# A change to a kernel

A Trainium2 kernel in raw Bass. Each change is traced through the code before it is run; then its result is given, and at the end why.

## The inputs

From the reference program:

~~~python
D_MODEL = 1024
BATCH = 1
SEQ = 512
DEPTH = 1
CHUNK = 64
RET_HEADS = 4
RET_QK_DIM = 256
RET_V_DIM = 256
RET_QK = RET_HEADS * RET_QK_DIM
RET_V = RET_HEADS * RET_V_DIM
POOL_WINDOWS = (2, 4, 8, 16)
POOL_GROUPS = 4
POOL_GROUP_DIM = 256
POOL_WIDTH = POOL_GROUPS * POOL_GROUP_DIM
N_BRANCH = 2
IN_WIDTH = 2 * RET_QK + 2 * RET_V + POOL_WIDTH + N_BRANCH * D_MODEL
D_FF = 2816
ROPE_BASE = 10000.0
NORM_EPS = 1e-6
FFN_RES_WEIGHT = 0.5
D_MIX = D_MODEL
D_CONV = D_MIX // 2
CONV_GROUPS = 8
CONV_GROUP_DIM = D_CONV // CONV_GROUPS
CONV_WIDTH = 3
GDN_HEADS = 4
GDN_HEAD_DIM = (D_MIX - D_CONV) // GDN_HEADS
GDN_WIDTH = GDN_HEADS * GDN_HEAD_DIM
GDN_CONV_WIDTH = 4
GDN_CHUNK = 64
D_IN_PROJ = 3 * D_CONV + 4 * GDN_WIDTH + 2 * GDN_HEADS
_drawn_inputs = setup_inputs
def setup_inputs(seed=0):
    out = dict(first_inputs(seed))
    for name, value in second_inputs(seed + 1).items():
        if name != "x":
            out[name + "_2"] = value
    return out
def setup_inputs(seed=0):
    import zlib
    import numpy as np
    out = dict(_drawn_inputs(seed))
    spreads = {}
    factors = {'norm_ffn1': 3.792,
     'norm_mix': 2.679,
     'gate_bias': 8.0,
     'pool_scale': 4.948,
     'norm_ffn2': 5.662,
     'gdn_dt_bias_2': 64.0,
     'gdn_out_norm_2': 3.844,
     'ffn2_norm_2': 3.477,
     'gdn_A_log_2': 8.0}
    for name, (base, spread) in spreads.items():
        noise = np.random.default_rng([zlib.crc32(name.encode()), seed]).standard_normal(out[name].shape)
        drawn = base * np.exp(spread * noise) if base else spread * noise
        out[name] = __import__('jax').numpy.asarray(drawn.astype(out[name].dtype))
    for name, factor in factors.items():
        out[name] = (out[name] * factor).astype(out[name].dtype)
    return out
~~~

## The kernel

This version passes the check below. Parts that the changes do not touch are left out, as marked.

~~~python
from contextlib import ExitStack
import numpy as np
import concourse.bass as bass
from concourse import mybir
F32 = mybir.dt.float32
F32R = mybir.dt.float32r
ALU = mybir.AluOpType
ACT = mybir.ActivationFunctionType
P = 128
S = 512
D = 1024
KD = D // P
# ... lines 13 to 21 left out
HI_SLOTS = 4
# ... lines 23 to 25 left out
TILES = 8
NPLAIN = (2, 1, 1, 2)
PRE = ((), (0, 1, 2), (0, 1, 2), ())
# ... lines 29 to 74 left out
RAW, LO, LOADS, LOADED, FREED = {}, {}, [], {}, {}
_free = {slot: -1 for slot in range(BUFFERS)}
_times = {slot: 0 for slot in range(BUFFERS)}
def _take(name, load, slots=BUFFERS):
# ... lines 79 to 85 left out
    after, _free[slot] = _free[slot], NB
# ... lines 87 to 126 left out
ONCE = ("rows", "kk", "qk", "turnl", "turna", "ks", "qs", "vn", "su", "av", "turno", "kn", "ka", "lb", "qsum", "turnk", "turnv",
        "csum", "chi", "clo", "sqq", "kc", "ve", "exp", "lt", "at", "ya", "yb", "vnc", "oq", "osq", "ort", "oh", "csq", "crt",
# ... lines 129 to 168 left out
RING = {job: int(bank) for job, bank in zip([job for job in PE_ORDER if job[0] in BANKED and job not in
                                             [("ab", (part,)) for part in range(1, 4)]], BANKS)}
VEC = {}
NV = 0
# ... lines 173 to 198 left out
def build(nc, weights, x_t, vectors, const0, const1, const2, out):
    with ExitStack() as ctx:
# ... lines 201 to 211 left out
        at = 0
        h, at = sbuf_at("h", at, [KD, S])
        x_hi, at = sbuf_at("x_hi", at, [KD, S], F32R)
        x_lo, at = sbuf_at("x_lo", at, [KD, S], F32R)
        wide = 4 * TILES * P
        w_at = [at + i * wide for i in range(4)]
        at += 4 * wide
        w_hi, at = sbuf_at("w_hi", at, [HI_SLOTS, TILES * P], F32R)
        square_r, _ = sbuf_at("square_r", at, [2, S], F32R)
        square, at = sbuf_at("square", at, [2, S])
        sumsq, at = sbuf_at("sumsq", at, [S])
        root, at = sbuf_at("root", at, [8])
        inv, at = sbuf_at("inv", at, [8])
        rstd, at = sbuf_at("rstd", at, [S])
        vec, at = sbuf_at("vec", at, [NV])
        cst, at = sbuf_at("cst", at, [NC0])
        rtok, at = sbuf_at("rtok", at, [8])
        w_ab, at = sbuf_at("w_ab", at, [KD, 16], F32R)
        ones_r, at = sbuf_at("ones_r", at, [P], F32R)
        gain3, at = sbuf_at("gain3", at, [KD])
        arena = (at + 2047) // 2048 * 2048
# ... lines 233 to 243 left out
        xm_f, _ = sbuf_at("xm_f", a, [KD // 2, 4, S // 2])
# ... lines 245 to 264 left out
        p_raw, b = sbuf_at("p_raw", a, [2, PADP + S])
# ... lines 266 to 343 left out
        x_mixed = sem("x_mixed")
# ... lines 345 to 363 left out
        sq_summed = sem("sq_summed")
# ... lines 365 to 486 left out
        for name in (["norm0", "norm1"] + [f"ret{i}" for i in range(HEADS)] + ["norm2", "norm3", "norm3b",
# ... lines 488 to 490 left out
        for name in (["norm0", "norm1"] + [f"ret{i}" for i in range(HEADS)] + ["norm2", "norm3b", "norm3", "norm4",
# ... lines 492 to 494 left out
        for name in (["norm0", "norm1"] + [f"ret{i}" for i in range(HEADS)] + ["norm2", "norm3", "norm3b", "norm4",
# ... lines 496 to 509 left out
        def _(sp):
            def load(i):
                slot, after = LOADS[i]
                if after >= 0:
                    sp.wait_ge(block_done, after + 1)
# ... lines 515 to 535 left out
        def _(pe):
# ... lines 537 to 546 left out
            def dense(n, a, hi, lo, middle=None, tiles=None, at=3, later=None):
                take_block(n)
                take_bank(a)
                for k in range(KD):
                    if tiles:
                        pe.wait_ge(tiles, k + 1)
                    last = product(n, k, acc[a % 4][:, :], hi[:, k, :], lo[:, k, :], k == 0, k == KD - 1)
                    if k == at and middle:
                        middle()
                    if k == 4 and later:
                        later()
                last.then_inc(block_done, 1)
# ... lines 559 to 569 left out
            def split_sum(name, pair=None):
                pair = square_r if pair is None else pair
                if SPLIT[name] == 0:
                    pe.wait_ge(rounded, 1)
                pe.wait_ge(sum_lo, SPLIT[name] + 1)
                if SUM[name]:
                    pe.wait_ge(rooted, SUM[name])
                if name == "ret0":
                    pe.wait_ge(tok_copied, 1)
                if name == "norm5":
                    pe.wait_ge(factors, FACTOR["e_q"])
                pe.matmul(sums[:, :], ones_r[:, :], pair[:, 1, :], start=True, stop=False)
                pe.matmul(sums[:, :], ones_r[:, :], pair[:, 0, :], start=False, stop=True).then_inc(summed, 1)
# ... lines 583 to 587 left out
            def operands(i, k):
                even, odd = 2 * k, 2 * k + 1
                if i == P1:
                    return x_hi[:, even, t1], x_lo[:, even, t1]
                if i == P2:
                    return x_hi[:, odd, t1], x_lo[:, odd, t1]
                if i == P3:
                    return x_hi[:, odd, t2], x_lo[:, odd, t2]
# ... lines 596 to 631 left out
            def plain_first(f, n, a):
                r = FFN_NORM[f]
                for k in range(KD):
# ... lines 635 to 640 left out
                    last = product(n, k, acc[0], x_hi[:, k, :], x_lo[:, k, :], k == 0, k == KD - 1)
                last.then_inc(block_done, 1)
                dense(n + 1, a + 1, x_hi, x_lo, middle=(lambda: split_sum(f"norm{r}")) if f else None,
                      at={1: 2, 2: 1, 3: 4}.get(f, 0))
                def second_sum():
                    if f == 0:
                        split_sum("norm0")
                    if f == 2:
                        pe.wait_ge(h_chain, 1)
                        split_sum("norm3b", square2_r)
                dense(n + 2, a + 2, x_hi, x_lo, middle=second_sum, at=0 if f else 3)
                dense(n + 3, a + 3, x_hi, x_lo)
# ... lines 653 to 676 left out
            def ffn(f):
                for p in range(2):
                    drain = OUT0[f"ffn{f}_in{p}"]
                    for i, (d, n0, plain) in enumerate(doubles(f, p)):
                        if plain and i == 0:
                            plain_first(f, n0, drain)
                        elif plain:
                            for b in range(4):
                                dense(n0 + b, drain + b, x_hi, x_lo)
# ... lines 686 to 689 left out
            def last_sum(t):
                if t == 0:
                    pe.wait_ge(rooted, SUM["norm5"] + 1)
                    pe.wait_ge(sq_summed, 7 * KD - 1)
# ... lines 694 to 723 left out
            def gated_mix(phase, hi, lo):
                first, out0 = FIRST[phase], OUT0[phase]
                for j, (kind, m) in enumerate(GATED):
                    if kind == "gate":
                        if phase == "ret_up" and m == 0:
                            tail = f"ret{HEADS - 1}"
                            dense(first, out0, x_hi, x_lo, middle=lambda: split_sum(tail), at=4)
                        else:
                            dense(first + j, out0 + j, x_hi, x_lo)
                    else:
                        if m == 0 and phase == "pool_up":
                            pe.wait_ge(drained, OUT0["pool_mix"] + 8)
                        dense(first + j, out0 + j, hi, lo, tiles=mix_done if m == 0 and phase == "ret_up" else None)
            emptied = {}
            ring = [acc[2], acc[3]] + mixb
            def take(job, semaphore, value):
                at = RING[job]
                if at in emptied:
                    pe.wait_ge(*emptied[at])
                elif at < 2:
                    pe.wait_ge(drained, OUT0["gdn"])
                emptied[at] = (semaphore, value)
                return ring[at]
            def piece(i):
# ... lines 748 to 751 left out
                if j < MIX2:
                    o, kk, last_kk = j, k, KD - 1
                    hi, lo = x_hi[:, k, :], x_lo[:, k, :]
# ... lines 755 to 768 left out
            def norm_four(i):
                split_sum("norm4")
            def token_four(i):
                token_turn("norm4")
            def ab(part):
# ... lines 774 to 778 left out
                for k in (2 * part, 2 * part + 1):
                    pe.matmul(bank[0:16, :], w_ab[:, k, :], x_hi[:, k, :], start=k == 0, stop=False)
                    last = pe.matmul(bank[0:16, :], w_ab[:, k, :], x_lo[:, k, :], start=False, stop=k == KD - 1)
# ... lines 782 to 898 left out
                for hd in range(HEADS):
                    last = pe.matmul(bank[:, hd * P:(hd + 1) * P], chunk(y_inv_t, c)[:, hd, :], v_tk[:, c, hd, :],
                                     start=True, stop=True)
                last.then_inc(vn_done, 1)
            def state_update(c):
                bank = take(("su", (c,)), state_done, c + 1)
                pe.wait_ge(vn_copied, c + 1)
                pe.wait_ge(k_dec, c + 1)
                for hd in range(HEADS):
                    last = pe.matmul(bank[:, hd * P:(hd + 1) * P], k_tk[:, c, hd, :], v_tk[:, c, hd, :],
                                     start=True, stop=True)
                last.then_inc(su_done, 1)
            def values_out(c):
                bank = take(("av", (c,)), o_done, c + 1)
                pe.wait_ge(vn_copied, c + 1)
                pe.wait_ge(at_copied, c + 1)
                for hd in range(HEADS):
                    last = pe.matmul(bank[:, hd * P:(hd + 1) * P], chunk(decay_a, c)[:, hd, :], v_tk[:, c, hd, :],
                                     start=True, stop=True)
                last.then_inc(o_sum_done, 1)
            def turn_o(c):
                bank = take(("turno", (c,)), o_gated, c + 1)
                pe.wait_ge(o_normed, c + 1)
                turn(bank, level_mp, c).then_inc(o_turned, 1)
            def conv_sum(i):
                bank = take(("csum", (i,)), c_mean, i + 1)
                pe.wait_ge(c_rest, i + 1)
                pe.wait_ge(group_done, 1)
                pe.matmul(bank[:, :], group_r[:, :], c_gate_r[:, i % 2, :], start=True, stop=False)
                pe.matmul(bank[:, :], group_r[:, :], square_r[:, i % 2, :], start=False, stop=True).then_inc(spread, 1)
            stages = dict(d=piece, norm=norm_four, tok=token_four, ab=ab, turnab=turn_ab, cum=cum, qsum=q_sum,
                          turnk=turn_k, turnv=turn_v, rows=rows, kk=key_products, qk=query_products, turnl=turn_l,
                          turna=turn_a, turnx=turn_x, first=first, second=second, ks=key_state, qs=query_state,
                          vn=new_values, su=state_update, av=values_out, turno=turn_o, csum=conv_sum)
            pe.wait_ge(cleared, 1)
            for i in range(IDLE):
                pe.matmul(sums[:, :], f_gate[:, 0, 0:P], f_gate[:, 1, :], start=True, stop=True)
            ffn(0)
            n, a = FIRST["pool_in"], OUT0["pool_in"]
            for k in range(KD):
                pe.wait_ge(x_done, KD + k + 1)
                if k == 0:
                    take_block(n)
# ... lines 942 to 950 stand in the diff
                n, a = FIRST[("v", "v2")[half]], OUT0[("v", "v2")[half]]
                for part in range(4):
                    b = n + part
                    take_block(b)
                    for kk in range(2):
                        k = 2 * part + kk
                        w = slice(kk * S, (kk + 1) * S)
                        for t in range(NT):
                            x = slice(t * P, (t + 1) * P)
                            if k == 0:
                                take_bank(a + t)
                            pe.matmul(acc[t][:, :], x_hi[:, k, x], w_hi[:, b % HI_SLOTS, w], start=k == 0, stop=False)
                            pe.matmul(acc[t][:, :], x_lo[:, k, x], w_hi[:, b % HI_SLOTS, w], start=False, stop=False)
                            last = pe.matmul(acc[t][:, :], x_hi[:, k, x], w_lo[LO[b]][:, w], start=False,
                                             stop=k == KD - 1)
                            if k == KD - 1 and t < NT - 1:
                                last.then_inc(v_bank, 1)
                    last.then_inc(block_done, 1)
            values(0)
            for j in range(4):
                dense(FIRST["pool_in2"] + j, OUT0["pool_in2"] + j, x_hi, x_lo)
            values(1)
            n, a = FIRST["pool_mix"], OUT0["pool_mix"]
            for g in range(4):
                pe.wait_ge(pooled_done, 2 * g + 2)
                take_block(n + g)
                for m in range(2):
                    take_bank(a + 2 * g + m)
                    for k in range(2):
                        last = product(n + g, 2 * k + m, acc[(a + 2 * g + m) % 4][:, :],
                                       pooled_hi[:, 2 * g + k, :], pooled_lo[:, 2 * g + k, :], k == 0, k == 1)
                last.then_inc(block_done, 1)
            gated_mix("pool_up", mix_hi, mix_lo)
            n, a = FIRST["heads"], OUT0["heads"]
            for hd in range(HEADS):
                b, o = n + 6 * hd, a + 6 * hd
                for j in range(2):
                    dense(b + j, o + j, x_hi, x_lo)
                if hd:
                    split_sum(f"ret{hd - 1}")
                for j in range(2, 5):
                    dense(b + j, o + j, x_hi, x_lo)
                def scores(i):
# ... lines 994 to 1008 left out
                dense(b + 5, o + 5, x_hi, x_lo, middle=early_scores, later=later_scores, at=0)
# ... lines 1010 to 1057 left out
        def _(act):
# ... lines 1059 to 1074 left out
            def square_of(r, m):
                i = KD * r + m
                if i >= 2:
                    act.wait_ge(sq_summed, i - 1)
# ... lines 1079 to 1086 left out
            def early_round(f, m):
                if m and m % 2 == 0 and m // 2 - 1 in PRE[f]:
                    round_mixed(f, m // 2 - 1)
            def residual(r, m, ready):
# ... lines 1091 to 1095 left out
                act.activation(x_hi[:, m, :], h[:, m, :], ACT.Copy, scale=gain_of(r, m)).then_inc(x_hi_done, 1)
# ... lines 1097 to 1103 left out
            def last_tile():
                m = KD - 1
                act.wait_ge(sq_summed, 7 * KD - 2)
# ... lines 1107 to 1129 left out
            def round_norm(r):
                round_sum(f"norm{r}", sumsq[:, :], sq_summed, KD * (r + 1))
# ... lines 1132 to 1192 left out
            def ffn(f):
                after = [1, 3, 4, 6][f]
                for p in range(2):
# ... lines 1196 to 1218 left out
                    for u in range(2 * HALVES[p]):
# ... lines 1220 to 1223 left out
                        if p:
                            for m in range(KD):
                                if OUT_END[p][m] // 8 == u:
                                    if after == 6 and m == KD - 1:
                                        last_tile()
                                    else:
                                        residual(after, m, (h_added, 16 * f + 8 + m + 1))
                                        if after == 3:
# ... lines 1232 to 1266 left out
            for i, (begin, end) in enumerate(X_PARTS):
                act.wait_ge(x_loaded[i], 16)
                for m in range(begin, end):
                    act.activation(x_hi[:, m, :], h[:, m, :], ACT.Copy, scale=vcol("norm_ffn1", m)).then_inc(x_hi_done, 1)
# ... lines 1271 to 1274 left out
            for m in range(KD):
                if m >= 4:
                    act.wait_ge(sq_summed, m - 3)
# ... lines 1278 to 1288 left out
            for j in range(16):
                split(n + j + LEAD)
                if j == 0:
                    round_norm(1)
                    take_root("norm1", 1.0 / D, rstd[:, :])
# ... lines 1294 to 1463 left out
            stages = dict(w=split_next, nhi=norm_round, nroot=norm_root, abc=ab_copy, abx=ab_functions,
                          cumx=cum_functions, left=left_exp, grp=group_round, sg=silu, ka=key_diagonal, sqq=square_q, rk=key_root,
                          kc=key_copy, exp=decay_exp, at=scores_turned, vnc=new_copy, tp=first_tap,
# ... lines 1467 to 1472 left out
            def mixed_square(m):
                act.wait_ge(sq_summed, KD * 5 + m - 1)
                act.activation(square[:, m % 2, :], h[:, m, :], ACT.Square).then_inc(sq_done, 1)
            for m in range(KD):
                act.wait_ge(drained, a + m + 1)
                act.activation(x_hi[:, m, :], h[:, m, :], ACT.Copy, scale=vcol("ffn2_norm_2", m)).then_inc(x_hi_done, 1)
# ... lines 1479 to 1488 left out
        def _(dve):
# ... lines 1490 to 1525 left out
                if n + 1 in DOUBLE_AT and DOUBLE_AT[n + 1][1] == P1:
                    weight_sum(DOUBLE_AT[n + 1][0], "s3")
                if n in DOUBLE_AT:
                    d, i = DOUBLE_AT[n]
                    if i in (P1, P2, P7):
                        weight_sum(d, {P1: "s2", P2: "s4", P7: "s1"}[i])
            def prepare(n):
                before(n)
                split(n)
            def mix_tokens(f, j):
                r = FFN_NORM[f]
                even, odd = gain_of(r, 2 * j), gain_of(r, 2 * j + 1)
                dve.wait_ge(b22_done, 4 * f + j + 1)
                dve.scalar_tensor_tensor(xm_f[:, j, U3, :], h[:, 2 * j, t2], even, xm_f[:, j, U3, :], ALU.mult,
                                         ALU.subtract).then_inc(x_mixed, 1)
                dve.tensor_tensor(xm_f[:, j, U1, :], h[:, 2 * j, t1], h[:, 2 * j, t2], ALU.subtract)
                dve.wait_ge(x_mixed, 12 * f + 3 * j + 1)
                dve.scalar_tensor_tensor(xm_f[:, j, T2, :], h[:, 2 * j, t1], even, xm_f[:, j, U3, :], ALU.mult,
                                         ALU.subtract).then_inc(x_mixed, 1)
                dve.wait_ge(x_mixed, 12 * f + 3 * j + 2)
                dve.scalar_tensor_tensor(xm_f[:, j, U4, :], h[:, 2 * j + 1, t1], odd, xm_f[:, j, T2, :], ALU.mult,
                                         ALU.subtract).then_inc(x_mixed, 1)
            def mixed_rest(f, j):
                dve.wait_ge(xm_hi_done, 4 * f + j + 1)
                dve.tensor_tensor(xm_lo[:, j, T2:U1, :], xm_f[:, j, T2:U1, :], xm_hi[:, j, T2:U1, :].bitcast(F32), ALU.subtract)
                dve.scalar_tensor_tensor(xm_lo[:, j, U1, :], xm_f[:, j, U1, :], gain_of(FFN_NORM[f], 2 * j),
                                         xm_hi[:, j, U1, :].bitcast(F32), ALU.mult, ALU.subtract).then_inc(xm_done, 1)
            def add_square(r, m):
                i = KD * r + m
                dve.wait_ge(sq_done, i + 1)
                if m == 0:
                    dve.wait_ge(summed, SUM[f"norm{r}"])
                    dve.tensor_copy(sumsq[:, :], square[:, 0, :]).then_inc(sq_summed, 1)
                else:
                    dve.wait_ge(sq_summed, i)
                    dve.tensor_tensor(sumsq[:, :], sumsq[:, :], square[:, m % 2, :], ALU.add).then_inc(sq_summed, 1)
                if r == 3:
                    dve.wait_ge(sq2_done, m + 1)
                    if m == 0:
                        dve.tensor_copy(sumsq2[:, :], square2[:, 0, :]).then_inc(sq2_summed, 1)
                    else:
                        dve.wait_ge(sq2_summed, m)
                        dve.tensor_tensor(sumsq2[:, :], sumsq2[:, :], square2[:, m % 2, :], ALU.add).then_inc(sq2_summed, 1)
# ... lines 1569 to 1575 stand in the diff
                dve.scalar_tensor_tensor(x_lo[:, m, :], h[:, m, :], gain_of(r, m), x_hi[:, m, :].bitcast(F32),
                                         ALU.mult, ALU.subtract).then_inc(x_done, 1)
            def add_tile(f, p, m):
                out0 = OUT0[f"ffn{f}_out{p}"]
                end, value = tile_end(f, p, m)
                if f == 2 and p == 0:
                    dve.scalar_tensor_tensor(h[:, m, :], h[:, m, :], vcol("norm_final", m), r_one[:, :], ALU.mult,
                                             ALU.mult).then_inc(h_final, 1)
                dve.wait_ge(END[end], value)
                dve.scalar_tensor_tensor(f_tmp[:, m % 2, :], acc[m % 4], 0.5, rstd[:, :], ALU.mult,
                                         ALU.mult).then_inc(drained, 1)
                if f == 2 and p == 0:
                    dve.wait_ge(h_final, m + 1)
                dve.wait_ge(drained, out0 + m + 1)
                dve.tensor_tensor(h[:, m, :], h[:, m, :], f_tmp[:, m % 2, :], ALU.add).then_inc(h_added, 1)
            def rest_sum(name, whole, pair=None):
                pair = square_r if pair is None else pair
                dve.wait_ge(sum_hi, SPLIT[name] + 1)
                dve.tensor_tensor(pair[:, 0, :], whole, pair[:, 1, :].bitcast(F32), ALU.subtract).then_inc(sum_lo, 1)
            def rest_norm(r):
                rest_sum(f"norm{r}", sumsq[:, :])
            def add_ret(hd):
                dve.wait_ge(ret_copied, 2 * hd + 2)
                dve.tensor_tensor(square[:, 0, :], square[:, 0, :], square[:, 1, :], ALU.add).then_inc(ret_normed, 1)
            def rest_ret(hd):
                dve.wait_ge(ret_normed, 3 * hd + 1)
                rest_sum(f"ret{hd}", square[:, 0, :])
            def last_tile():
                m, a = KD - 1, OUT0["ffn3_out1"] + KD - 1
                def evacuate_half(t):
                    half = slice(t * S // 2, (t + 1) * S // 2)
                    dve.wait_ge(tail_pe, TAIL_PE["done", t])
                    step(dve.scalar_tensor_tensor(f_tmp[:, m % 2, half], acc[(a + t) % 4][:, half], 0.5, rstd[:, half],
                                                  ALU.mult, ALU.mult))
                    dve.tensor_tensor(h[:, m, half], h[:, m, half], f_tmp[:, m % 2, half], ALU.add).then_inc(tail_dve, 1)
                def inverse(t):
                    dve.wait_ge(tail_act, TAIL_ACT["root", t])
                    dve.reciprocal(inv[:, 2 * t:2 * t + 2], root[:, 2 * t:2 * t + 2]).then_inc(tail_dve, 1)
                def scaled(t, tiles):
                    half = slice(t * S // 2, (t + 1) * S // 2)
                    dve.wait_ge(tail_pe, TAIL_PE["spread", t])
                    for i in tiles:
                        dve.wait_ge(y_scaled, i + 1 if i < m else KD + t)
# ... lines 1619 to 1656 left out
            def plain_first(f, d, n0, a):
# ... lines 1658 to 1670 left out
                if f:
                    mixed_rest(f, 0)
                else:
                    mix_tokens(f, 0)
                gate_plain(d, n0 + 2, a, 1)
                mix_tokens(f, 2 if f else 1)
                prepare(n0 + 5)
                mixed_rest(f, 1 if f else 0)
                up_plain(d, n0 + 3, a, 1)
            def plain_next(f, d, n0, a):
                prepare(n0 + 2)
                mix_tokens(f, 3 if f else 2)
                gate_plain(d, n0, a, 0)
                hidden_rest(d - 1)
                prepare(n0 + 3)
                mixed_rest(f, 2 if f else 1)
                if f == 0:
                    mix_tokens(f, 3)
                up_plain(d, n0 + 1, a, 0)
                prepare(n0 + 4)
                gate_plain(d, n0 + 2, a, 1)
                mixed_rest(f, 3 if f else 2)
                prepare(n0 + 5)
                up_plain(d, n0 + 3, a, 1)
                if f == 0:
                    mixed_rest(f, 3)
            def plain_only(f, d, n0, a):
                r = FFN_NORM[f]
                mix_tokens(f, 3)
                rest_norm(r)
                if f == 2:
                    rest_sum("norm3b", sumsq2[:, :], square2_r)
                prepare(n0 + 2)
                if f == 2:
                    chained_mean()
                prepare(n0 + 3)
                if f == 2:
                    chained_sum()
                before(n0 + 4)
                if f != 2:
                    split(n0 + 4)
                invert_root("norm3b" if f == 2 else f"norm{r}", rstd[:, :])
                gate_plain(d, n0, a, 0)
# ... lines 1714 to 1720 stand in the diff
                up_plain(d, n0 + 3, a, 1)
            def ffn(f):
                after = [1, 3, 4, 6][f]
                for p in range(2):
                    for i, (d, n0, plain) in enumerate(doubles(f, p)):
                        a = OUT0[f"ffn{f}_in{p}"] + 4 * i
                        if plain:
                            (plain_next if i else plain_first if NPLAIN[f] == 2 else plain_only)(f, d, n0, a)
                            continue
                        before(n0 + P2)
                        if i and d - 1 in SEVEN:
                            hidden(d - 1)
                        split(n0 + P2)
                        prepare(n0 + P7)
                        if d - 1 in SEVEN:
                            dve.wait_ge(hid_done, HID_COUNT[d - 1] - 1)
                        dve.wait_ge(f_acted, 2 * d + 1)
                        dve.wait_ge(block_done, n0 + P6 + 1)
                        dve.tensor_tensor(f_gate[:, :, t2], r_b, f_s[:, :, :], ALU.subtract).then_inc(quad, 1)
                        prepare(n0 + P5)
                        dve.wait_ge(block_done, n0 + P2 + 1)
                        dve.tensor_tensor(f_gate[:, :, t1], r_a, rstd[:, :].unsqueeze(1).to_broadcast([P, 2, S])[:, :, t1],
                                          ALU.mult).then_inc(quad, 1)
                        prepare(n0 + P4)
                        dve.wait_ge(block_done, n0 + P7 + 1)
                        dve.tensor_tensor(f_up[:, :, t2], r_b, f_s[:, :, :], ALU.subtract).then_inc(quad, 1)
                        if i:
                            hidden_rest(d - 1)
                        prepare(n0 + P3)
                        dve.wait_ge(block_done, n0 + P5 + 1)
                        dve.wait_ge(quad, made(d, "u3"))
                        dve.tensor_tensor(f_up[:, :, t2], f_up[:, :, t2], r_c, ALU.subtract).then_inc(quad, 1)
                        prepare(n0 + 7)
                        dve.wait_ge(block_done, n0 + P4 + 1)
                        dve.tensor_tensor(f_up[:, :, t1], r_b, f_s[:, :, :], ALU.subtract).then_inc(quad, 1)
                        prepare(n0 + 8)
                        dve.wait_ge(block_done, n0 + P3 + 1)
                        dve.wait_ge(quad, made(d, "u2"))
                        dve.tensor_tensor(f_gate[:, :, t2], r_c, f_gate[:, :, t2], ALU.subtract).then_inc(quad, 1)
                        dve.wait_ge(quad, made(d, "c12"))
                        dve.tensor_tensor(f_gate[:, :, t2], f_gate[:, :, t2],
                                          rstd[:, :].unsqueeze(1).to_broadcast([P, 2, S])[:, :, t2],
                                          ALU.mult).then_inc(quad, 1)
                    first = FIRST[f"ffn{f}_out{p}"]
                    for u in range(2 * HALVES[p]):
                        prepare(first + u + LEAD)
                        if u == 0:
                            hidden(d)
                        if u == 1:
                            hidden_rest(d)
                            if f == 2 and p == 0:
                                invert_root("norm3", r_one[:, :])
                        for m in range(KD):
                            if OUT_END[p][m] // 8 != u:
                                continue
                            if f == 3 and p == 1 and m == KD - 1:
                                last_tile()
                                continue
                            add_tile(f, p, m)
                            if p and after != 6:
# ... lines 1781 to 1788 stand in the diff
                    if phase == "ret_up" and j == 0:
                        add_ret(HEADS - 1)
                        rest_ret(HEADS - 1)
                    split(first + j + LEAD)
                    if phase == "ret_up" and j == 0:
                        ret_tail_inverse(HEADS - 1)
                    dve.wait_ge(block_done, first + j + 1)
                    bank = acc[(out0 + j) % 4][:, :]
                    if kind == "gate":
                        if sig0 + m >= 2:
                            dve.wait_ge(m_sig_done, sig0 + m - 1)
                        if phase == "ret_up" and m < 2:
                            dve.wait_ge(g_ready, 2 * HEADS)
                        dve.tensor_tensor(m_tmp[:, m % 2, :], bank, rstd[:, :], ALU.mult).then_inc(drained, 1)
                        if phase == "ret_up" and m == 0:
                            ret_tail_norm(HEADS - 1)
                            ret_tail_split(HEADS - 1)
                        continue
                    dve.wait_ge(m_sig_done, sig0 + m + 1)
                    if phase == "pool_up":
                        dve.tensor_tensor(merged1[:, m, :], bank, m_sig[:, m % 2, :], ALU.mult).then_inc(drained, 1)
                    else:
                        dve.tensor_tensor(m_tmp[:, m % 2, :], bank, m_sig[:, m % 2, :], ALU.mult).then_inc(drained, 1)
                        dve.wait_ge(drained, out0 + j + 1)
                        dve.tensor_tensor(merged1[:, m, :], merged1[:, m, :], m_tmp[:, m % 2, :],
                                          ALU.add).then_inc(merged_sum, 1)
                        dve.wait_ge(merged_hi_done, m + 1)
                        dve.tensor_tensor(merged_lo[:, m, :], merged1[:, m, :], merged_hi[:, m, :].bitcast(F32),
                                          ALU.subtract).then_inc(merged_done, 1)
            def ret_tail_inverse(hd):
                invert_root(f"ret{hd}", sumsq[:, :])
            def ret_tail_norm(hd):
                for e in range(2):
                    dve.tensor_tensor(r_raw[:, e, :], r_raw[:, e, :], sumsq[:, :], ALU.mult).then_inc(ret_normed, 1)
            def ret_tail_split(hd):
                for e in range(2):
                    j = 2 * hd + e
                    dve.wait_ge(mix_hi_done, KD + j + 1)
                    dve.tensor_tensor(mix_lo[:, j, :], r_raw[:, e, :], mix_hi[:, j, :].bitcast(F32),
                                      ALU.subtract).then_inc(mix_done, 1)
            dve.memset(f_gate[:, :, :], 0.0).then_inc(cleared, 1)
            dve.wait_ge(w_split_begun, 1)
# ... lines 1831 to 1841 left out
            for m in range(KD):
                dve.wait_ge(sq_done, m + 1)
                pair = square if m % 4 < 2 else square2
                if m == 0:
                    dve.tensor_copy(sumsq[:, :], pair[:, 0, :]).then_inc(sq_summed, 1)
                else:
                    dve.wait_ge(sq_summed, m)
                    dve.tensor_tensor(sumsq[:, :], sumsq[:, :], pair[:, m % 2, :], ALU.add).then_inc(sq_summed, 1)
# ... lines 1850 to 1857 left out
            for b in range(16):
# ... lines 1859 to 1861 left out
                if b == 0:
                    rest_norm(1)
                    split(n + 1 + LEAD)
                    invert_root("norm1", rstd[:, :])
# ... lines 1866 to 1943 left out
            for m in range(KD):
# ... lines 1945 to 1949 left out
                add_square(2, m)
# ... lines 1951 to 2208 left out
                dve.wait_ge(c_normed, 2 * i + 1)
                dve.scalar_tensor_tensor(c_y[:, i % 2, :], c_y[:, i % 2, :], vcol("conv_out_norm_2", i),
                                         c_gate[:, i % 2, :], ALU.mult, ALU.mult).then_inc(c_normed, 1)
            def conv_lo(i):
                dve.wait_ge(c_hi, i + 1)
                for lane in range(LANES):
                    dve.wait_ge(y_step[lane], LEVELS + 1)
                    dve.wait_ge(x_copied[lane], LEVELS)
                dve.tensor_tensor(final_lo[:, 3 - i, :], c_y[:, i % 2, :], final_hi[:, i, :].bitcast(F32),
                                  ALU.subtract).then_inc(c_split, 1)
            stages = dict(w=split_next, nlo=norm_rest, ninv=norm_inverse, nsq=norm_square, tinv=four_token_inverse, abi=ab_inputs, logd=log_decay, left=left,
                          nk=key_scale, eq=query_eps, ev=evacuate, taps=taps, mg=merge, rows=rows, ld=lower, kn=diagonal, lb=lower_scale, la=scores,
                          yi=first_inverse, ysub=next_inverse, ve=value_scale, r=read_state, st=new_state, oa=out_add,
                          om=out_mean, on=out_norm, og=out_gate, ol=out_lo, ct=conv_taps, clo=conv_rest, cmean=conv_mean,
                          cinv=conv_inverse, cn=conv_norm, cl=conv_lo, pm=level, lt=pair_lower, xr=inverse_side, ya=inverse_even, yb=inverse_odd)
            dve.wait_ge(zeroed, 2)
            for stage, args in DVE_ORDER:
                stages[stage](*args)
            n, a = FIRST["mix2_out"], OUT0["mix2_out"]
            for m in range(KD):
                if m % 2 == 0:
                    dve.wait_ge(half_done, 4 + m // 2 + 1)
                else:
                    dve.wait_ge(block_done, n + m // 2 + 1)
                dve.tensor_tensor(h[:, m, :], acc[(a + m) % 4][:, :], h[:, m, :], ALU.add).then_inc(drained, 1)
                if m:
                    rest_of(5, m - 1)
                if m % 2 == 0 and m < KD - 2:
                    prepare(n + m // 2 + LEAD)
            rest_of(5, KD - 1)
            prepare(n + 3 + LEAD)
            ffn(3)
        @block.gpsimd
        def _(pool):
            step = counter(pool, pool_step)
            def add_square(r, m):
                i = KD * r + m
                pool.wait_ge(sq_done, i + 1)
                if m == 0:
                    if r:
                        pool.wait_ge(summed, SUM[f"norm{r}"] if r < 6 else len(SUM))
                    pool.tensor_copy(sumsq[:, :], square[:, 0, :]).then_inc(sq_summed, 1)
                else:
# ... lines 2252 to 2261 stand in the diff
                        pool.wait_ge(tail_act, TAIL_ACT["copy", t])
                        for m in POOL_LAST:
                            pool.wait_ge(y_scaled, m + 1)
                            pool.tensor_tensor(h[:, m, half], h[:, m, half], rstd[:, half], ALU.mult).then_inc(h_final, 1)
            ffn(0)
            pool.memset(p_raw[:, :, 0:PADP], 0.0)
            pool.memset(p_sum[:, :, 0:PADP], 0.0).then_inc(zeroed, 1)
            pool.wait_ge(summed, SUM["norm1"] + 1)
            pool.dma_start(k1c[:, :], const1).then_inc(k1_loaded, 16)
            pool.wait_ge(zeroed, 1)
            for j in range(8):
                g, u = j // 2, j % 2
                pool.wait_ge(drained, OUT0[("pool_in", "pool_in2")[j // 4]] + j % 4 + 1)
                src, width, to = p_raw[:, u, :], 1, 0
                while width < POOL[g]:
                    step(pool.tensor_tensor(p_sum[:, to, PADP:], src[:, PADP:], src[:, PADP - width:PADP + S - width],
                                            ALU.add))
                    src, width, to = p_sum[:, to, :], 2 * width, 1 - to
                if j >= 2:
                    pool.wait_ge(pooled_done, j - 1)
                step(pool.tensor_scalar(p_out[:, u, :], src[:, PADP:], 1.0 / POOL[g], None, ALU.mult))
                step(pool.tensor_tensor(p_out[:, u, 0:PADP], src[:, PADP:2 * PADP],
                                        cst[:, C_EDGE + g * PADP:C_EDGE + (g + 1) * PADP], ALU.mult))
                pool.tensor_tensor(p_out[:, u, :], p_out[:, u, :], p_raw[:, u, PADP:],
                                   ALU.subtract).then_inc(pool_out_done, 1)
            a = OUT0["heads"]
            def ret_gate(hd):
                for e in range(2):
                    pool.wait_ge(ret_normed, 3 * hd + e + 2)
                    pool.tensor_tensor(r_raw[:, e, :], r_raw[:, e, :], silu_g[:, e, :], ALU.mult).then_inc(ret_gated, 1)
            for hd in range(HEADS):
                o = a + 6 * hd
                for pair in range(2):
                    pool.wait_ge(drained, o + 2 * pair + 1)
                    pool.tensor_tensor(qk[:, 2 * pair, :], rot[:, 0, :], rot[:, 1, :], ALU.subtract).then_inc(rotated, 1)
                    pool.wait_ge(drained, o + 2 * pair + 2)
                    pool.tensor_tensor(qk[:, 2 * pair + 1, :], rot[:, 2, :], rot[:, 3, :], ALU.add).then_inc(rotated, 1)
                if hd:
                    ret_gate(hd - 1)
                for e in range(2):
                    pool.wait_ge(m_sig_done, 8 + 2 * hd + e + 1)
                    pool.tensor_tensor(silu_g[:, e, :], m_tmp[:, e, :], m_sig[:, e, :], ALU.mult).then_inc(g_ready, 1)
            ret_gate(HEADS - 1)
            ffn(1)
            ffn(2)
            pool.memset(c_raw[:, :, 0:4], 0.0).then_inc(zeroed, 1)
            pool.wait_ge(summed, SUM["norm4"] + 1)
            pool.dma_start(k2c[:, :], const2).then_inc(k2_loaded, 16)
            a = OUT0["gdn"]
            def masked_inverse(lane, k):
                pool.wait_ge(y_step[lane], k + 1)
                pool.tensor_tensor(pair_of(pair_y, lane), pair_of(pair_v, lane), over_heads(C_SIDE + k * P),
                                  ALU.mult).then_inc(y_masked[lane], 1)
            def key_decay(c):
                pool.wait_ge(ab_act, 3)
                pool.wait_ge(k_copied, HEADS)
                pool.tensor_tensor(k_tk[:, c, :, :], k_tk[:, c, :, :], per_head("e_left", c), ALU.mult).then_inc(k_dec, 1)
            stages = dict(kd=key_decay, tm=masked_inverse)
            for stage, args in POOL_ORDER:
                stages[stage](*args)
            for m in range(KD):
                add_square(5, m)
            ffn(3)
def _blocks(w, order=None):
    k, m = w.shape
    return w.reshape(k // P, P, m // P, P).transpose(2, 1, 0, 3)
def _pad(b):
    out = np.zeros((b.shape[0], P, TILES, P), np.float32)
    out[:, :, :b.shape[2]] = b
    return out
def _ffn_blocks(w_in, w_out, plain):
    w_in, w_out = _blocks(w_in), _blocks(w_out)
    for p in range(2):
        k0, nk = 2 * HALVES[0] * p, 2 * HALVES[p]
        for a in range(k0, k0 + nk, 2):
            if a < 2 * plain:
                yield np.stack([w_in[a], w_in[KF + a], w_in[a + 1], w_in[KF + a + 1]])
                continue
            gate, up = (w_in[i:i + 2].transpose(1, 0, 2, 3)[None] for i in (a, KF + a))
            yield from (gate[:, :, :, 0::2], up[:, :, :, 0::2], up[:, :, :, 1::2], gate[:, :, :, 1::2])
        tiles = np.stack([w_out[m, :, k0 + k] for m, k in OUT_SEQ[p]])
        yield tiles.reshape(nk, TILES, P, P).transpose(0, 2, 1, 3)
def _gated(gates, up):
    return np.stack([(gates if kind == "gate" else up)[m] for kind, m in GATED])
def _weights(v):
    yield from _ffn_blocks(v["ffn1_w_in"][0], v["ffn1_w_out"][0], NPLAIN[0])
    w = _blocks(v["w_in"][0])
    q, k, g, p, gates = w[0:8], w[8:16], w[24:32], w[32:40], w[40:56]
    wv = v["w_in"][0][:, 2 * D:3 * D].reshape(4, 2, P, 2, S)
    wv = wv.transpose(3, 0, 2, 1, 4).reshape(8, P, TILES, P)
    yield from (p[:4], wv[:4], p[4:], wv[4:])
# ... lines 2353 to 2422 left out
~~~

## The check

Each version is built for the chip and then run in the instruction-level simulator with its race detector on. The run must end, and the outputs must be finite and agree with the reference within bounds. A version can fail by a data race, a semaphore race, a deadlock, NaN or inf, wrong values, a read of memory that it has not written, or a refusal by the build. The simulator fills memory that was never written with NaN and refuses most reads of bytes that still belong to an earlier tile.

## Change 1, to the kernel above

~~~diff
--- before.py
+++ after.py
@@ -942,9 +942,8 @@
                     take_bank(a)
                 last = product(n, k, acc[a % 4][:, :], x_hi[:, k, :], x_lo[:, k, :], k == 0, k == KD - 1)
             last.then_inc(block_done, 1)
-            split_sum("norm1")
             for j in range(1, 4):
-                dense(n + j, a + j, x_hi, x_lo)
+                dense(n + j, a + j, x_hi, x_lo, middle=(lambda: split_sum("norm1")) if j == 1 else None, at=0)
                 if j == 2:
                     token_turn("norm1")
             def values(half):
@@ -1569,7 +1568,7 @@
             def early_mix(f, m):
                 if m and m % 2 == 0 and m // 2 - 1 in PRE[f]:
                     mix_tokens(f, m // 2 - 1)
-                if m % 2 and m < KD - 1 and (m - 3) // 2 in PRE[f]:
+                if m % 2 and (m - 3) // 2 in PRE[f]:
                     mixed_rest(f, (m - 3) // 2)
             def rest_of(r, m):
                 dve.wait_ge(x_hi_done, KD * r + m + 1)
@@ -1714,7 +1713,6 @@
                 if f == 2:
                     split(n0 + 4)
                 up_plain(d, n0 + 1, a, 0)
-                mixed_rest(f, 2)
                 mixed_rest(f, 3)
                 gate_plain(d, n0 + 2, a, 1)
                 prepare(n0 + 5)
@@ -1781,8 +1779,7 @@
                                 if after == 3:
                                     early_mix(2, m)
                                 rest_of(after, m)
-                                if after == 3:
-                                    add_square(3, m)
+                                add_square(after, m)
             def gated_mix(phase, sig0):
                 first, out0 = FIRST[phase], OUT0[phase]
                 for j, (kind, m) in enumerate(GATED):
@@ -2252,10 +2249,9 @@
                     pool.wait_ge(sq_summed, i)
                     pool.tensor_tensor(sumsq[:, :], sumsq[:, :], square[:, m % 2, :], ALU.add).then_inc(sq_summed, 1)
             def ffn(f):
-                r = [1, 3, 4, 6][f]
-                if r != 3:
-                    for m in range(KD if f < 3 else KD - 1):
-                        add_square(r, m)
+                if f == 3:
+                    for m in range(KD - 1):
+                        add_square(6, m)
                 if f == 3:
                     for t in range(2):
                         half = slice(t * S // 2, (t + 1) * S // 2)
~~~

### Trace

1. Hunks in order.
 - PE: `split_sum("norm1")` moves from before `dense(n + 1)` to `middle` at k == 0 of that call. It touches bank `sums`, `square_r`, `sum_lo`, `rooted`, `summed`.
 - DVE `early_mix`: the guard `m < KD - 1` goes, so m = 7 is admitted. It touches `xm_lo`, `xm_f`, `xm_hi`, `xm_hi_done`, `xm_done`.
 - DVE `plain_only`: `mixed_rest(f, 2)` goes.
 - DVE `ffn`: `add_square(after, m)` runs for after = 1, 3, 4 instead of 3 only. It touches `square`, `sumsq`, `sq_done`, `sq_summed`, `summed`.
 - Pool `ffn`: the `add_square` loops for f = 0 and f = 2 go; f = 3 keeps m = 0..6 with r = 6.

2. PE hunk. Is the lambda's argument bound, and is the bank separate? The name is a literal. The product goes to `acc[(a+1) % 4]` and the sum goes to `sums`, another tensor in the passing code. `dense` runs `take_block(n+1)`, `take_bank(a+1)`, the k = 0 product, then waits `sum_lo >= SPLIT["norm1"] + 1`. DVE gives that in `rest_norm(1)` at b == 0, ACT gives the other half in `round_norm(1)` at j == 0, after `split(n + LEAD)`. Neither printed line waits for the end of block n+1, so no cycle appears here. The consumer `token_turn("norm1")` is issued after j == 2, still behind the sum. The `sums` group, opened and closed inside the middle call, lies in another bank, so the open accumulation in the acc bank keeps its own zero region, as the Trainium skill's PSUM page describes it (bank × quadrants).

3. `early_mix` by hand for PRE = (0, 1, 2). m = 2: mix 0. m = 3: rest (3-3)//2 = 0. m = 4: mix 1. m = 5: rest 1. m = 6: mix 2. m = 7: rest (7-3)//2 = 2, new. m = 1 gives -1, not in PRE. For f = 0 and 3 PRE is empty. So `mixed_rest(f, 2)` runs once, for f = 1 and f = 2, and `plain_only` (NPLAIN 1 at f = 1, 2) drops exactly that one. `xm_done` still rises in the order 0, 1, 2, 3.

4. Can m = 7 stall on `xm_hi_done >= 4f + 3`? ACT's `early_round(f, 6)` calls `round_mixed(f, 2)`, fed by `mix_tokens(f, 2)` at DVE's m = 6. ACT's square at r = 3, m = 6 has i = 30 and waits `sq_summed >= 29`, which DVE's `add_square(3, 4)` supplied. No cycle. The exact bytes of `xm_lo` and what they alias are left out; by m = 7 DVE has waited for the last tile's products in `add_tile`, so PE's reads for the older use are over in that case. The loop for norm 2 is left out in part.

5. DVE `add_square` counts. r = 1, m = 0: i = 8, waits `sq_done >= 9` and `summed >= SUM["norm1"]`, copies, `sq_summed` 8 to 9. m = 4: waits `sq_summed >= 12`, gives 13. m = 7: waits 15, gives 16. ACT's `square_of(1, 2)` has i = 10 and waits `sq_summed >= 9`, supplied by m = 0. DVE's order is `add_tile(m)`, `rest_of(m)`, `add_square(m)`; ACT needs only `h_added` and the count two tiles back. It runs without a cycle. r = 4 gives 33 to 40 in the same way.

6. Is the handover of `sq_summed` to Pool for norm 5 ordered? Pool m = 0 of r = 5 waits `sq_done >= 41` and `summed >= SUM["norm5"]`. The norm 4 sum had to be rounded first, and `round_norm(4)` waits `sq_summed` at KD * 5 = 40. The DVE increments are complete by then. That concern is closed.

7. Removed waits on Pool. The old `ffn(0)` on Pool ran `add_square(1, 0..7)`, whose `pool.wait_ge(sq_done, i + 1)` reached 16. This kept Pool behind ACT's squares of the finished residual, thus behind all of ffn 0. What stood behind it? The next lines are
 `pool.memset(p_raw[:, :, 0:PADP], 0.0)` and `pool.memset(p_sum[:, :, 0:PADP], 0.0).then_inc(zeroed, 1)`.
 Neither has a wait of its own; the first wait after them is `summed >= SUM["norm1"] + 1`. With f = 0 the new `ffn` executes nothing: `if f == 3` is false twice. Between block start and the memset Pool has only `step = counter(...)` and two function definitions. So the memset of `p_raw` is Pool's first instruction, at kernel start.

8. Whose bytes are those then? `xm_f, _ = sbuf_at("xm_f", a, [KD // 2, 4, S // 2])` discards its end and leaves `a` as it was, and `p_raw, b = sbuf_at("p_raw", a, [2, PADP + S])` also starts at `a`. xm_f holds 4 * 4 * 256 * 4 = 16384 bytes per partition. p_raw's row 0 pad is at a, its row 1 pad at a + 4 * (PADP + 512), both inside xm_f if `a` is unchanged over the omitted lines. Those lines (245 to 264) cannot be seen, but both lie past `arena`, which is laid out again per phase.

9. Who uses them during ffn 0? DVE's `mix_tokens(0, j)` reads and writes `xm_f[:, j, U3, :]`, and writes U1, T2 and U4. Its waits are `b22_done` and `x_mixed`, neither raised by Pool; the producer of b22 has no printed wait on `zeroed`. In reverse, Pool's memset waits for nothing. So the Pool write and the first-phase accesses are unordered. The engines are independent processors that only semaphores order, in the Trainium skill's big-picture page. If the memset lands early, ffn 0 also overwrites the pad zeros before the pooling reads `src[:, PADP - width:...]`, giving wrong pooled edges.

10. The same hole again: the old `ffn(2)` on Pool held back `pool.memset(c_raw[:, :, 0:4], 0.0)` by `sq_done` up to 40. The old and new `ffn(1)` are both empty on Pool. Now, after `ret_gate(HEADS - 1)`, Pool reaches this memset while the gated mix, ffn 1 and ffn 2 are still running on arena bytes. `c_raw`'s address is left out; its pad is again zeroed with no wait. The later `k1c` and `k2c` DMAs keep their own `summed` waits and remain placed after norms 1 and 4.

11. Remaining Pool stages wait on `drained`, `pooled_done`, `ret_normed`, `m_sig_done`, all absolute counts, so early arrival there is harmless. `add_square(6, 0..6)` for f = 3 is unaltered, and DVE skips after == 6.

12. Weighing. The arithmetic moves (steps 2 to 6) hold on the printed lines. The fault is the lost ordering of the pad memsets with the feed-forward phases that share the arena: first p_raw/p_sum against ffn 0, then c_raw against ffn 1 and 2. Forecast: the race detector should report Pool's memset against an access of the aliased feed-forward tensor, ahead of any comparison of values. The remaining doubt is the omitted address lines; wrong values would be the second form of the same fault.

Verdict before the run: it fails with a data race (chance of passing: 7 in 100).

### Result

The version failed with a data race.

~~~text
RaceCondition: Single-core race (core 0)
WRITE(xm_f) without proper synchronization with prior op WRITE(p_raw) which is Pool instruction #5, but this WRITE is only synchronized with Pool instructions through #4.
Prior Instruction I-21411 :  PL Memset out=[dt.float32@p_raw_set:[[1056, 128], [528, 2], [1, 16]]] mode=Const constant=0 
Current Instruction I-17334 : DVE TensorScalarPtr wait:S[x_mixed]>=1 out=[dt.float32@xm_f_set:[[4096, 128], [1, 256]]] in=[dt.float32@h_set:[[4096, 128], [1, 256]], dt.float32@vec_set:[[225, 128], [1, 1]], dt.float32@xm_f_set+256:[[4096, 128], [1, 256]]] op0=AluOpType.mult reverse0=False op1=AluOpType.subtract reverse1=False apply_transpose=False is_tensor_scalar_addr=False is_scalar_tensor_tensor=True is_tensor_tensor_scan=False negate_second_output=False  update:S[x_mixed]++1
~~~

## Trying a fix

Steps 7 to 9 found this fault: Pool instruction #5, I-21411, is the unwaited `p_raw` memset, and DVE's I-17334 writes `xm_f` in `mix_tokens(0, 0)`. Each pad memset needs its removed `sq_done` bound, 16 and, for step 10's `c_raw`, 40; the moved sums can stay on DVE.

~~~diff
--- before.py
+++ after.py
@@ -2261,4 +2261,5 @@
                             pool.tensor_tensor(h[:, m, half], h[:, m, half], rstd[:, half], ALU.mult).then_inc(h_final, 1)
             ffn(0)
+            pool.wait_ge(sq_done, 2 * KD)
             pool.memset(p_raw[:, :, 0:PADP], 0.0)
             pool.memset(p_sum[:, :, 0:PADP], 0.0).then_inc(zeroed, 1)
@@ -2301,4 +2302,5 @@
             ffn(1)
             ffn(2)
+            pool.wait_ge(sq_done, 5 * KD)
             pool.memset(c_raw[:, :, 0:4], 0.0).then_inc(zeroed, 1)
             pool.wait_ge(summed, SUM["norm4"] + 1)
~~~

ACT's sixteenth and fortieth squares follow `h_added` for the last tiles of ffn 0 and ffn 2, so both memsets again come after those phases. The counts equal the last ones that the removed loops awaited, and no square up to them needs Pool's sums now, so no cycle should arise. The remaining risk is a second fault hidden behind this race, in the moved norm 1 sum or in `mixed_rest(f, 2)` at m = 7, whose aliases are left out. Chance of passing: 83 in 100.

The patched version passed the check.

The pass confirms that the two waits remove the reported race without a deadlock; the patched version was not run on a chip. The patch cures the fault and gives up only the early memsets, keeping the moved sums. The `c_raw` wait was not tested alone, and that buffer's overlap rests on left-out lines. "needs its removed `sq_done` bound" is too strong: another count raised after the same phase would order the memset too. That ACT's squares follow `h_added` rests partly on left-out lines of `residual`.

## Why change 1 failed

Engines are independent processors that only semaphores order, as the Trainium skill's big-picture page states. Before the change, the `sq_done` waits inside Pool's `add_square(1, m)` supplied that order for the pad memsets, although they were written for the sums. A chip would be harmed too: with the zeros written early, ffn 0 puts activations into the pad that `src[:, PADP - width:PADP + S - width]` later reads (not run).

The trace in hindsight. The forecast before the first run was right, and steps 7 to 9 decided it. The message settles step 8's doubt over the left-out lines between the two placements, since `p_raw` and `xm_f` do overlap.

Step 7 is wrong in "the memset of `p_raw` is Pool's first instruction": the message numbers it #5, though the printed Pool block shows no instruction ahead of it that would order it after ffn 0.

Step 11's list of waits is incomplete: the printed `masked_inverse` waits `y_step`, and `key_decay` waits `ab_act` and `k_copied`. These are absolute counts too, so its conclusion does not change.

Step 3's call of `early_mix` for f = 1, step 8's "laid out again per phase", step 9's claim on the `b22_done` producer, step 4's reading of `xm_lo` aliasing and step 10's `c_raw` overlap rest on left-out lines. Step 10's second fault was not reported. The patched version waits for `sq_done` 40 there, which restores the old order; whether the failing version truly raced there was not shown by a run.

To carry over. When work moves off an engine, list the waits that leave with it, and check each later read or write on that engine that the remaining waits do not order against other engines' accesses to overlapping bytes, also under another buffer's name.
